# A change to a kernel

A Trainium2 kernel in raw Bass. Each change is traced through the code before it is run; then its result is given, and at the end why.

## The inputs

From the reference program:

~~~python
D_MODEL = 1024
BATCH = 1
SEQ = 512
DEPTH = 2
DEC_BATCH = 8
DEC_SEQ = 16
PAST_LEN = 256
CHUNK = 64
N_A_LAYERS = DEPTH // 2
N_B_LAYERS = DEPTH - N_A_LAYERS
MLSTM_INNER = 2 * D_MODEL
MLSTM_HEADS = 4
MLSTM_HEAD_DIM = MLSTM_INNER // MLSTM_HEADS
QKV_BLOCK = 4
CONV_WIDTH = 4
MLA_HEADS = 8
QK_NOPE_DIM = 128
QK_ROPE_DIM = 64
V_HEAD_DIM = 128
KV_LORA_RANK = 256
Q_LORA_RANK = 384
MLA_GATE_WIDTH = MLA_HEADS * V_HEAD_DIM
MLA_SCALE = 1.0 / math.sqrt(QK_NOPE_DIM + QK_ROPE_DIM)
ROPE_BASE = 10000.0
Q_BLOCK = 128
EPS = 1e-6
kernel_name = "yoco_mlstm_mla_stream_step"
~~~

The reference program's inputs, by name, type and shape:

~~~text
x_prompt: float32 [1, 512, 1024]
x_sample: float32 [8, 16, 1024]
state_mlstm_C: float32 [1, 8, 4, 512, 512]
state_mlstm_n: float32 [1, 8, 4, 512]
state_mlstm_m: float32 [1, 8, 4]
state_mlstm_conv: float32 [1, 8, 3, 2048]
cache_mla_ckv: float32 [8, 256, 256]
cache_mla_kpe: float32 [8, 256, 64]
a_norm_w: float32 [1, 1024]
a_w_in: float32 [1, 1024, 4096]
a_conv_w: float32 [1, 4, 2048]
a_conv_b: float32 [1, 2048]
a_w_q: float32 [1, 512, 4, 4]
a_w_k: float32 [1, 512, 4, 4]
a_w_v: float32 [1, 512, 4, 4]
a_w_gates: float32 [1, 6144, 8]
a_b_gates: float32 [1, 8]
a_outnorm_w: float32 [1, 2048]
a_skip: float32 [1, 2048]
a_w_out: float32 [1, 2048, 1024]
kv_norm_w: float32 [1024]
kv_w_dkv: float32 [1024, 320]
kv_latent_norm_w: float32 [256]
kv_w_uk: float32 [256, 8, 128]
kv_w_uv: float32 [256, 8, 128]
b_norm_w: float32 [1, 1024]
b_w_in: float32 [1, 1024, 1408]
b_q_norm_w: float32 [1, 384]
b_w_uq: float32 [1, 384, 1536]
b_w_out: float32 [1, 1024, 1024]
final_norm_w: float32 [1024]
~~~

## The kernel

This version passes the check below. Parts that the changes do not touch are left out, as marked.

~~~python
import math
from contextlib import ExitStack
import concourse.bass as bass
from concourse import mybir
F32 = mybir.dt.float32
BF16 = mybir.dt.bfloat16
ACT = mybir.ActivationFunctionType
ALU = mybir.AluOpType
AX_X = mybir.AxisListType.X
P = 128
SEQ, STREAMS, STEP, PAST = 512, 8, 16, 256
T = SEQ + STREAMS * STEP
TT = T // P
# ... lines 14 to 19 left out
HEADS, HD = 4, 512
# ... lines 21 to 106 left out
def program(nc, i, o):
    with ExitStack() as ctx:
# ... lines 109 to 117 left out
        bank = [pb(f"bank_{n}", 512) for n in range(4)]
# ... lines 119 to 176 left out
        names = """const_in ones_ready squares root normed tap0 conv_done xc_ready gates_read tail_kept
# ... lines 178 to 184 left out
            bc_mm bc_out m_rows key_turned kz_ready kn_ready q_ready part_ready part_added exp_ready score_mm score_out small_mm small_out upd_mm upd_done pv_mm norm_done turn_mm turn_out pc_mm pc_out y_added weights_summed prod_mm prod_kept prod_sum y_mixed pool_mixed basis_x_ready """.split()
        (const_in, ones_ready, squares, root, normed, tap0, conv_done, xc_ready, gates_read, tail_kept,
# ... lines 187 to 192 left out
         bc_mm, bc_out, m_rows, key_turned, kz_ready, kn_ready, q_ready, part_ready, part_added, exp_ready, score_mm, score_out, small_mm, small_out, upd_mm, upd_done,
# ... lines 194 to 606 left out
        def _(pe):
# ... lines 608 to 735 left out
                product(1, w_mix[s][:, 1], x_mix[:, 1], True, prod_mm)
                pe.wait_ge(A.free[1], c.all(A.free[1]))
                product(2, w_mix[s][:, 0], x_mix[:, 0], True, prod_mm)
            def third_product(n, s):
                if isinstance(n, int) and n == 2:
                    pe.wait_ge(pool_mixed, 5)
                product(3, w_mix[s][:, 2], x_mix[:, 2], True, prod_mm)
            def last_products(n, s):
                pe.wait_ge(prod_kept, c.next(prod_kept))
                product(0, ring[:, 2 * s, lower, :], xh[:, lower, 0:HALF], False, prod_mm)
                pe.wait_ge(prod_sum, c.all(prod_sum, ahead=1))
                product(1, w_mix[s][:, 3], xh[:, lower, HALF:T], True, A.fill[0])
                c.skip(A.free[0])
            def fourth_product(n, s, sums=3):
                pe.wait_ge(w_in[2 * s + 1], c.next(w_in[2 * s + 1], step=16))
                pe.wait_ge(prod_sum, c.all(prod_sum, ahead=sums))
                if isinstance(n, int) and n == 2:
                    pe.wait_ge(pool_mixed, 6)
                product(3, ring[:, 2 * s + 1, lower, :], x_mix[:, 3], False, A.fill[1])
                c.skip(A.free[1])
                c.skip(prod_sum, 4)
            for n in range(NI):
                if n == 2:
                    c.skip(pool_mixed, 2)
                stage_a(n)
            turn_value(0, last_turns[0])
            pe.wait_ge(gates_read, 1)
            for q in (1, 0):
                for a in range(2):
                    last = mm(bank[2 * q + a][0:HEADS, 0:HALF], gsel[:, a, q, :], gate_rows, start=True, stop=True)
                last.then_inc(G.fill[q], c.up(G.fill[q]))
            turn_value(1, last_turns[1])
            pe.wait_ge(A.free[1], c.all(A.free[1]))
            turn_value(2, last_turns[2])
            pe.wait_ge(gates_read, 2)
            for t in range(3, TT):
                turn_value(t, last_turns[t])
            leave(c)
            def turn_keys(h, tiles):
                if tiles[0] == 0:
                    pe.wait_ge(hk_in, 16 * (h + 1))
                    if h:
                        pe.wait_ge(pc_out, KH * h - 1)
                    else:
                        pe.wait_ge(v_done, LAST_TURNED + 3)
                for m in tiles:
                    t = turn_order(h)[m]
                    if h == 0 and m == 1:
                        pe.wait_ge(vs_ready, TT * HEADS - 3)
                    if h == 0 and m == 3:
                        pe.wait_ge(bc_out, 1)
                    if h == 0 and m == 4:
                        pe.wait_ge(G.bfree[0], c.all(G.bfree[0], ahead=1))
                    if h and m == 1:
                        pe.wait_ge(pc_out, KH * h)
                    if h and m >= 2:
                        pe.wait_ge(upd_done, 4 * (STEPS * h - 1) - 5 + m)
                    for q in range(KH):
                        last = nc.tensor.transpose(turn_bank(h, m)[:, q * P:(q + 1) * P], kc[:, q, t * P:(t + 1) * P], ident[:])
                    last.then_inc(key_turned, 1)
            def broadcast_first_m():
                pe.wait_ge(sel_ready, 1)
                pe.wait_ge(kn_ready, 3)
                mm(bank[1][:, :], ones_f[0:HEADS, :], msel[0:HEADS, 0:SEQ], start=True, stop=True)
                mm(small[:, 64:64 + P], ones_f[0:HEADS, :], msel[0:HEADS, SEQ:T], start=True, stop=True)
                mm(small[:, 64 + P:64 + 2 * P], ones_f[0:HEADS, :], wisel[0:HEADS, :],
                   start=True, stop=True).then_inc(bc_mm, 1)
            def keys_of(t):
                return range(t + 1) if t < NP else [NP]
            def weights_of(s, t):
                return pt[:, OFF[s] + (t - s) * P:OFF[s] + (t - s + 1) * P]
            def key_sum(t):
                lhs = ptsum[:, t * P:(t + 1) * P] if 0 < t < NP else weights_of(t, t)
                return mm(small[:, S_DEN + t:S_DEN + t + 1], lhs, ones_f[:, 0:1], start=True, stop=True, skip_group_check=True)
            def old_sum(h, q):
                return mm(small[:, S_NQ:S_NQ + STREAMS], q_t[:, q, :], n_t[:, h, q, :],
                          start=q == 0, stop=q == KH - 1, skip_group_check=True)
            def scores(h, t):
                if t == 0:
                    pe.wait_ge(part_added, keys_added(h))
# ... lines 816 to 821 stand in the diff
                    else:
                        pe.wait_ge(v_done, LAST_TURNED + 2)
                if h and t >= 2:
                    pe.wait_ge(score_out, TT * h + t - 1)
                q0 = t * P
                for q in range(KH):
                    last = mm(score_bank(h, t), k_t[:, q, q0:q0 + P], xc[:, h * KH + q, q0:q0 + WID[t]],
                              start=q == 0, stop=q == KH - 1)
                    if q == KH - 1:
                        last.then_inc(score_mm, 1)
                    if t == 0:
                        old_sum(h, q)
            def small_sums(h):
                if h == 0:
                    pe.wait_ge(bc_out, 1)
                    pe.wait_ge(G.bfree[0], c.all(G.bfree[0], ahead=1))
                    pe.wait_ge(cols_ready, 4)
                pe.wait_ge(score_out, TT * h + 1)
                key_sum(0)
                for t in range(1, NP):
                    pe.wait_ge(weights_summed, (NP - 1) * h + t)
                    key_sum(t)
                pe.wait_ge(score_out, TT * (h + 1))
                key_sum(NP).then_inc(small_mm, 1)
            pe.wait_ge(v_done, LAST_TURNED + 1)
            scores(0, 0)
            turn_keys(0, range(3))
            scores(0, 1)
            broadcast_first_m()
            pe.wait_ge(exp_rows, c.all(exp_rows, ahead=2))
            for q, row in enumerate((a_row, em_row, wu_row)):
                for t in range(TT):
                    at = (q * TT + t) * HEADS
                    last = nc.tensor.transpose(bank[0][:, at:at + HEADS], row[0:HEADS, t * P:(t + 1) * P],
                                               ident[0:HEADS, 0:HEADS])
            at = 3 * TT * HEADS
            last = nc.tensor.transpose(bank[0][:, at:at + HEADS], wi_row[0:HEADS], ident[0:HEADS, 0:HEADS])
            pe.wait_ge(sel_ready, 2)
            op = mm(bank[0][:, DEC_AT:DEC_AT + HEADS * STREAMS], ones_f[0:HEADS, :],
                                decsel[0:HEADS].rearrange("p a b -> p (a b)"), start=True, stop=True)
            op.then_inc(G.bfill[0], c.up(G.bfill[0]))
            pe.wait_ge(gates_read, 3)
            for t in range(2, TT):
                if t == NP:
                    pe.wait_ge(bc_out, 1)
                scores(0, t)
            turn_keys(0, range(3, TT))
            def stream_own(h):
                if h:
                    pe.wait_ge(norm_done, TT * h)
                mm(stream_h, weights_of(NP, NP), v_s[h % 2], start=True, stop=False, skip_group_check=True)
            def step(h, n, turns):
                s = STEPS * h + n
                par, q = divmod(n, KH)
                pe.wait_ge(c_in[s % CS], 16 * (s // CS + 1))
                if n == 0:
                    pe.wait_ge(qm_ready, h + 1)
                    pe.wait_ge(kn_ready, TT + h)
                for g in range(4):
                    rows = slice(32 * g, 32 * g + 32)
                    last = mm(stream_h[rows, :], qm[:, q, par, rows], ct[s % CS][:, g, :], start=False,
                              stop=n == STEPS - 1, skip_group_check=True, tile_position=(0, 32 * g))
                if n == STEPS - 1:
                    last.then_inc(pv_mm, 1)
                if n == 0:
                    pe.wait_ge(kz_ready, 2 * (h + 1))
                if s:
                    pe.wait_ge(upd_done, 4 * s)
                if turns:
                    pe.wait_ge(turn_out, turns)
                if n == STEPS - 1 and h + 1 < HEADS:
                    pe.wait_ge(kn_ready, TT + h + 1)
                    pe.wait_ge(kw_ready, KH * (h + 2))
                for g in range(4):
                    rows = slice(32 * g, 32 * g + 32)
                    mm(bank[g][:, :], kz[h % 2][rows, par, q, :], v_s[h % 2][rows], start=True, stop=True,
                       tile_position=(32 * g, 0)).then_inc(upd_mm, 1)
            def prompt_values(h, t):
                if t == 0:
                    pe.wait_ge(hv_in, 32 * (h + 1))
                if t >= 2:
                    pe.wait_ge(norm_done, TT * h + t - 1)
                for s in keys_of(t):
                    last = mm(pair_bank[t % 2], weights_of(s, t), vh[:, s, :], start=s == 0, stop=s == t)
                last.then_inc(pv_mm, 1)
            def turn(h, t, steps):
                pe.wait_ge(norm_done, TT * h + t + 1)
                pe.wait_ge(upd_done, 4 * steps - 3)
                if TT * h + t:
                    pe.wait_ge(turn_out, TT * h + t)
                for q in range(KH):
                    last = nc.tensor.transpose(bank[0][:, q * P:(q + 1) * P], hn[t % 2][:, q * P:(q + 1) * P], ident[:])
                last.then_inc(turn_mm, 1)
            def prompt_c(h, q, tiles):
                if tiles[0] == 0:
                    if q == 0:
                        pe.wait_ge(kw_ready, KH * (h + 1))
                    if q < 2:
                        pe.wait_ge(norm_done, TT * h + 3 + q)
                    else:
                        pe.wait_ge(pc_out, KH * h + q - 1)
                if q == KH - 1:
                    pe.wait_ge(kwsum_ready, h + 1)
                    pe.wait_ge(small_out, 2 * h + 1)
                for t in tiles:
                    last = mm(pair_bank[q % 2], kh[:, q, t, :], vh[:, t, :], start=t == 0, stop=t == NP - 1)
                    if t == NP - 1:
                        last.then_inc(pc_mm, 1)
                    if q == KH - 1:
                        new_n(h, t)
            def new_n(h, q):
                at = S_NS + q * STREAMS
                mm(small[:, at:at + STREAMS], kh[:, q, NP, :], wb[:, h, :], start=True, stop=True,
                   skip_group_check=True)
                last = mm(small[:, S_NP + q:S_NP + q + 1], kwsum[:, q, :], ones_f[:, 0:1], start=True, stop=True,
                          skip_group_check=True)
                if q == KH - 1:
                    last.then_inc(small_mm, 1)
            def first_out(ks):
                for q in ks:
                    if q == 0:
                        pe.wait_ge(pc_out, KH * HEADS)
                        pe.wait_ge(y_ready, 2 * HEADS - 2)
                    if q == NI - KH:
                        pe.wait_ge(y_ready, 2 * HEADS)
                    if q % KD == 0:
                        pe.wait_ge(w_in[q // KD], c.all(w_in[q // KD], ahead=1, step=16))
                    last = tokens(work[0], ring[:, q // KD, q % KD, :], xc[:, q, :], q == 0, q == NI - 1)
                return last
            early, late = [0, 1], [2, 3]
            for h in range(HEADS):
                s0, t0 = STEPS * h, TT * h
                small_sums(h)
                prompt_values(h, 0)
                stream_own(h)
                step(h, 0, t0)
                prompt_values(h, 1)
                step(h, 1, t0)
                prompt_values(h, 2)
                turn(h, 0, s0 + 2)
                prompt_values(h, 3)
                step(h, 2, t0 + 1)
                prompt_c(h, 0, early)
                turn(h, 1, s0 + 3)
                prompt_c(h, 0, late)
                step(h, 3, t0 + 2)
                prompt_c(h, 1, early)
                turn(h, 2, s0 + 4)
                prompt_c(h, 1, late)
                step(h, 4, t0 + 3)
                prompt_c(h, 2, early)
                turn(h, 3, s0 + 5)
                prompt_c(h, 2, late)
                step(h, 5, t0 + 4)
                prompt_c(h, 3, early + late)
# ... lines 977 to 984 stand in the diff
                    first_out(range(0, 2))
                    step(h, 7, t0 + 4)
                    first_out(range(2, 9))
                    turn(h, NP, s0 + 8)
                    first_out(range(9, NI)).then_inc(C.fill[0], 1)
            pe.wait_ge(norm_done, TT * HEADS)
            pe.wait_ge(small_out, 2 * HEADS)
            for q in range(2):
                c.skip(w_in[q], 1, 16)
            c.skip(C.fill[0])
            c.skip(C.free[0])
            for q in range(NI):
                if q % KD == 0:
                    pe.wait_ge(w_in[2 + q // KD], c.next(w_in[2 + q // KD], step=16))
                last = tokens(work[1], ring[:, 2 + q // KD, q % KD, :], xc[:, q, :], q == 0, q == NI - 1)
            last.then_inc(C.fill[1], c.up(C.fill[1]))
            c.skip(C.free[1])
            def out_block(dst, weights, tokens_of, raised):
                for k in range(KD):
                    last = mm(dst[:, 0:HALF], weights[:, k, :], tokens_of[:, k, :], start=k == 0, stop=k == KD - 1)
                last.then_inc(raised, c.up(raised))
            def out_pair(m):
                first = m == 1
                if first:
                    pe.wait_ge(C.free[0], c.all(C.free[0]))
                else:
                    pe.wait_ge(prod_kept, c.all(prod_kept))
                pe.wait_ge(w_in[0], c.next(w_in[0], step=16))
                out_block(quarter[0], ring[:, 0], xc[:, 0:KD, 0:HALF], prod_mm)
                if first:
                    pe.wait_ge(upd_done, 4 * STEPS * HEADS)
                    pe.wait_ge(turn_out, TT * HEADS)
                else:
                    pe.wait_ge(C.free[1], c.all(C.free[1]))
                pe.wait_ge(w_in[1], c.next(w_in[1], step=16))
                out_block(bank[0], ring[:, 1], xc[:, KD:NI, 0:HALF], prod_mm)
                if first:
                    pe.wait_ge(y_mixed, 4)
                pe.wait_ge(w_in[3], c.next(w_in[3], step=16))
                c.skip(w_in[2], 1, 16)
                out_block(bank[1], ring[:, 3], y_mix[3], prod_mm)
                pe.wait_ge(pool_mixed, c.all(pool_mixed, ahead=3))
                out_block(bank[2], o_mix[1], y_mix[1], prod_mm)
                pe.wait_ge(pool_mixed, c.all(pool_mixed, ahead=4))
                c.skip(pool_mixed, 4)
                out_block(bank[3], o_mix[0], y_mix[0], prod_mm)
                pe.wait_ge(C.free[1], c.all(C.free[1]))
                out_block(quarter[2], o_mix[2], y_mix[2], C.fill[1])
                pe.wait_ge(C.free[0], c.all(C.free[0]))
                out_block(quarter[3], o_mix[3], xc[:, KD:NI, HALF:T], C.fill[0])
                c.skip(prod_kept)
                for s in range(2):
                    c.skip(C.free[s])
            for m in range(1, OUT_PAIRS):
                out_pair(m)
            pe.wait_ge(prod_kept, c.all(prod_kept))
            pe.wait_ge(w_in[0], c.next(w_in[0], step=16))
            for k in out_tile_order:
                pe.wait_ge(normed, c.next(normed))
                last = tokens(work[0], ring[:, 0, k, :], xk[:, k, :], k == out_tile_order[0], k == out_tile_order[-1])
            last.then_inc(Dd.fill[0], c.up(Dd.fill[0]))
            c.skip(Dd.free[0])
            pe.wait_ge(squares_summed, c.next(squares_summed))
            c.skip(squares, KD)
            for a in range(2):
                last = mm(bank[a][:, 0:HALF], ones_f[:], gate[:, 0, a * HALF:(a + 1) * HALF], start=True, stop=True)
            last.then_inc(G.bfill[2], c.up(G.bfill[2]))
            pe.wait_ge(C.free[1], c.all(C.free[1]))
            c.skip(root, 2)
            def weights(slot):
                pe.wait_ge(w_in[slot], c.next(w_in[slot], step=16))
                return lambda k: ring[:, slot, k, :]
            def mean_square(sq_tiles, n):
                pe.wait_ge(squares_summed, c.next(squares_summed))
                c.skip(squares, n)
                for a in range(2):
                    last = mm(bank[a][:, 0:HALF], ones_f[:], sq_tiles[:, 0, a * HALF:(a + 1) * HALF],
                              start=True, stop=True)
                last.then_inc(G.bfill[3], c.up(G.bfill[3]))
            project(Dd, 1, weights(1), xk, KD)
# ... lines 1065 to 1120 left out
            def stage_e(p):
# ... lines 1122 to 1148 left out
                def scores(t):
                    n = (t + 1) * P
                    if t == 0:
                        pe.wait_ge(rotated, c.next(rotated))
                        if p == 0:
                            pe.wait_ge(tok_ready, c.next(tok_ready))
                    for a in range(2):
                        if (due := c.all(E.bfree[a])) is not None:
                            pe.wait_ge(E.bfree[a], due)
                        mm(bank[a][:, 0:n], qn[a][:, t * P:(t + 1) * P], kn[a][:, 0:n], start=True, stop=False)
                    for a in range(2):
                        rows = slice(a * ROPE, (a + 1) * ROPE)
                        op = mm(bank[a][:, 0:n], qpe[rows, t * P:(t + 1) * P], kpe[rows, 0:n], start=False, stop=True,
                                tile_position=(a * ROPE, 0))
                        op.then_inc(E.bfill[a], c.up(E.bfill[a]))
                        c.skip(E.bfree[a])
# ... lines 1165 to 1219 left out
                scores(0)
                filler(8, 3)
                scores(1)
                turn(0)
                filler(6, 3)
                scores(2)
                turn(1)
                filler(4, 2)
                scores(3)
# ... lines 1229 to 1301 left out
        def _(act):
# ... lines 1303 to 1422 left out
            def keep_key(h, m):
# ... lines 1424 to 1426 left out
                raised = kn_ready if h == 0 or m == 0 else kw_ready
                if raised is kn_ready:
# ... lines 1429 to 1462 left out
            def stream_keys(h):
                act.wait_ge(kn_ready, TT + h)
# ... lines 1465 to 1679 left out
        def _(dve):
# ... lines 1681 to 1947 left out
            def weighted_scores(h, t):
                dve.wait_ge(score_mm, TT * h + t + 1)
                dve.wait_ge(exp_ready, TT * h + t + 1)
                own_cols = pt[:, OFF[t]:OFF[t] + WID[t]]
                op = v.tensor_tensor(own_cols, score_bank(h, t), own_cols, ALU.mult)
                op.then_inc(score_out, 1)
            def keep_sums(h):
                dve.wait_ge(small_mm, 2 * h + 1)
                v.tensor_copy(den_s, small[:, 0:16]).then_inc(small_out, 1)
                dve.wait_ge(small_out, 2 * h + 1)
            def statistics(h, t):
                src = pair_bank[t % 2] if t < NP else stream_h
                own, den = tiny[:, t], den_s[:, S_DEN + t:S_DEN + t + 1]
                dve.wait_ge(pv_mm, TT * h + t + 1)
                v.bn_stats(st6[:, t], src).then_inc(dve_own, c.up(dve_own))
                if t == NP:
                    v.tensor_tensor(nqm, den_s[:, S_NQ:S_NQ + STREAMS], wq_mask[:, h], ALU.mult).then_inc(dve_own, c.up(dve_own))
                    dve.wait_ge(dve_own, c.all(dve_own))
                    v.reduce_sum(nq[:, 0:1], nqm, AX_X).then_inc(dve_own, c.up(dve_own))
                    dve.wait_ge(dve_own, c.all(dve_own))
                    v.tensor_tensor(nq[:, 1:2], nq[:, 0:1], den, ALU.add).then_inc(dve_own, c.up(dve_own))
                    dve.wait_ge(dve_own, c.all(dve_own))
                    den = nq[:, 1:2]
                v.scalar_tensor_tensor(own[:, 1:2], den, -1.0, den, ALU.mult, ALU.max).then_inc(dve_own, c.up(dve_own))
                dve.wait_ge(dve_own, c.all(dve_own))
                v.bn_aggr(mv[:, t], st6[:, t]).then_inc(dve_own, c.up(dve_own))
                v.tensor_tensor(own[:, 1:2], own[:, 1:2], cols[:, 1, t, h:h + 1], ALU.max).then_inc(dve_own, c.up(dve_own))
                dve.wait_ge(dve_own, c.all(dve_own))
                v.reciprocal(own[:, 2:3], own[:, 1:2]).then_inc(dve_own, c.up(dve_own))
                dve.wait_ge(dve_own, c.all(dve_own))
                op = v.tensor_scalar(own[:, 4:5], mv[:, t, 1:2], own[:, 2:3], None, ALU.mult)
                op.then_inc(dve_own, c.up(dve_own))
                dve.wait_ge(dve_own, c.all(dve_own))
                op = v.tensor_scalar(own[:, 3:4], own[:, 4:5], own[:, 2:3], EPS, ALU.mult, ALU.add)
                op.then_inc(var_ready, 1)
            def update(h, n):
                s, par = STEPS * h + n, n // KH
                for g in range(4):
                    b = 2 * g + par
                    dve.wait_ge(upd_mm, 4 * s + g + 1)
                    op = v.scalar_tensor_tensor(ct[s % CS][:, g, :], ct[s % CS][:, g, :], decb[:, h, b:b + 1],
                                                bank[g][:, :], ALU.mult, ALU.add)
                    op.then_inc(upd_done, 1)
            def new_n(h):
                op = v.tensor_tensor(n_t[:, h], n_t[:, h],
                                     decb[:, h].unsqueeze(1).to_broadcast([P, KH, STREAMS]), ALU.mult)
                op.then_inc(dve_own, c.up(dve_own))
                dve.wait_ge(dve_own, c.all(dve_own))
                dve.wait_ge(small_mm, 2 * h + 2)
                op = v.tensor_tensor(n_t[:, h], n_t[:, h],
                                     small[:, S_NS:S_NS + KH * STREAMS].rearrange("p (a b) -> p a b", b=STREAMS), ALU.add)
                op.then_inc(dve_own, c.up(dve_own))
                v.tensor_copy(p_n[:, h], small[:, S_NP:S_NP + KH]).then_inc(small_out, 1)
            def add_skip(h, part, tile, chunks=range(KH)):
                dve.wait_ge(turn_out, TT * h + tile + 1)
                for q in chunks:
                    n = h * KH + q
                    raised = y_added if q == KH - 1 else dve_own
                    v.scalar_tensor_tensor(h_t[:, q, part], xc[:, n, part], vec[:, V_SK + n:V_SK + n + 1],
                                           h_t[:, q, part], ALU.mult, ALU.add).then_inc(raised, c.up(raised))
            def head_front(h):
                stream_weights(h)
                weight_args(h)
            dve.wait_ge(bc_out, 1)
            weight_args(0)
            column_masks()
            for t in range(NP):
                weighted_scores(0, t)
            stream_weights(0)
            weighted_scores(0, NP)
            stream_queries(0)
            for h in range(HEADS):
                keep_sums(h)
                statistics(h, 0)
                update(h, 0)
                statistics(h, 1)
                update(h, 1)
                statistics(h, 2)
                statistics(h, 3)
                if h:
                    add_skip(h - 1, slice(SEQ, T), NP)
                update(h, 2)
                update(h, 3)
                update(h, 4)
                add_skip(h, slice(0, SEQ), NP - 1, range(2))
                update(h, 5)
                add_skip(h, slice(0, SEQ), NP - 1, range(2, KH))
                new_n(h)
# ... lines 2036 to 2047 stand in the diff
            add_skip(HEADS - 1, slice(SEQ, T), NP)
            dve.wait_ge(x1_in, c.next(x1_in, step=16))
            for s in range(CS):
                dve.wait_ge(c_out[s], 16 * HEADS * STEPS // CS)
            left, right = slice(0, HALF), slice(HALF, T)
            def mix_y(q, a, b):
                v.tensor_tensor(y_mix[q], a, b, ALU.subtract).then_inc(y_mixed, c.up(y_mixed))
            def scaled_x(n):
                op = v.tensor_scalar(xk[:, n, :], x1[:, n, :], vec[:, V_KN + n:V_KN + n + 1], None, ALU.mult)
                op.then_inc(normed, c.up(normed))
            def out_tile(s):
                dve.wait_ge(C.fill[s], c.next(C.fill[s]))
                x = two(x1[:, s, :])
                v.tensor_tensor(x, x, halves(work[s]), ALU.add).then_inc(C.free[s], c.up(C.free[s]))
                dve.wait_ge(C.free[s], c.all(C.free[s]))
                scaled_x(s)
            dve.wait_ge(y_ready, 2 * HEADS)
            mix_y(0, xc[:, 0:KD, right], xc[:, 0:KD, left])
            dve.wait_ge(y_mixed, 1)
            mix_y(1, xc[:, KD:NI, right], y_mix[0])
            out_tile(0)
            dve.wait_ge(misc_in, 16 * 9)
            dve.wait_ge(y_mixed, 2)
            mix_y(3, xc[:, KD:NI, left], y_mix[1])
            mix_y(2, xc[:, KD:NI, right], xc[:, 0:KD, right])
            out_tile(1)
            def add_to(x, part, raised=None):
                raised = raised or dve_own
                v.tensor_tensor(x, x, part, ALU.add).then_inc(raised, c.up(raised))
            def both(ap):
                return ap.unsqueeze(1).to_broadcast([P, 2, HALF])
            for m in range(1, OUT_PAIRS):
                top_tile, low_tile = x1[:, 2 * m, :], x1[:, 2 * m + 1, :]
                dve.wait_ge(prod_kept, NI - 2 + m)
                add_to(top_tile[:, left], o1_kept)
                dve.wait_ge(prod_mm, out_product(m, SECOND))
                dve.wait_ge(dve_own, c.all(dve_own))
                add_to(top_tile[:, left], bank[0][:, 0:HALF])
                dve.wait_ge(prod_mm, out_product(m, FOURTH))
                add_to(low_tile[:, left], bank[1][:, 0:HALF])
                dve.wait_ge(prod_mm, out_product(m, SIXTH))
                v.tensor_tensor(o2, bank[2][:, 0:HALF], o1_kept, ALU.add).then_inc(dve_own, c.up(dve_own))
                dve.wait_ge(dve_own, c.all(dve_own))
                add_to(low_tile[:, left], o2)
                dve.wait_ge(prod_mm, out_product(m, FIFTH))
                v.tensor_tensor(o4, bank[3][:, 0:HALF], o2, ALU.add).then_inc(dve_own, c.up(dve_own))
                dve.wait_ge(dve_own, c.all(dve_own))
                add_to(x1[:, 2 * m:2 * m + 2, right], both(o4))
                dve.wait_ge(C.fill[1], c.next(C.fill[1]))
                dve.wait_ge(dve_own, c.all(dve_own))
                add_to(two(low_tile), both(quarter[2]), C.free[1])
                dve.wait_ge(C.free[1], c.all(C.free[1]))
                scaled_x(2 * m + 1)
                dve.wait_ge(C.fill[0], c.next(C.fill[0]))
                add_to(top_tile[:, right], quarter[3], C.free[0])
                dve.wait_ge(C.free[0], c.all(C.free[0]))
                scaled_x(2 * m)
            invert(rstd[:])
            for n, dst in enumerate((ckv[:, 0, :], ckv[:, 1, :], pe_raw)):
                w = n % 2
                dve.wait_ge(Dd.fill[w], c.next(Dd.fill[w]))
                op = v.tensor_tensor(two(dst), halves(work[w]), two(rstd[:]), ALU.mult)
                op.then_inc(Dd.free[w], c.up(Dd.free[w]))
                for k in range(4 * n, min(4 * n + 4, KD)):
                    scale_norm(xb, x1, V_BN, rstd[:], k, normed)
            invert(lrstd)
            for k in range(RT):
                scale_norm(ckv, ckv, V_LN, lrstd, k, latents_ready if k == RT - 1 else dve_own)
            dve.wait_ge(misc_in, 16 * 9)
            def rotate(out, done):
                v.tensor_tensor(out, pe_raw, rope_c, ALU.mult).then_inc(dve_own, c.up(dve_own))
                dve.wait_ge(rope_swapped, c.next(rope_swapped))
                v.tensor_tensor(rot, rot, rope_s, ALU.mult).then_inc(dve_own, c.up(dve_own))
                dve.wait_ge(dve_own, c.all(dve_own))
                v.tensor_tensor(out, out, rot, ALU.add).then_inc(done, c.up(done))
            rotate(kpe, rotated)
            invert(qrstd)
            for k in range(QT):
                scale_norm(cq, cq, V_QN, qrstd, k, latents_ready if k == QT - 1 else dve_own)
            def row_max(bufs, b, n, hide=False):
# ... lines 2128 to 2600 left out
    after = token[:, None] > token[None, :]
# ... lines 2602 to 2671 left out
~~~

## The check

Each version is built for the chip and then run in the instruction-level simulator with its race detector on. The run must end, and the outputs must be finite and agree with the reference within bounds. A version can fail by a data race, a semaphore race, a deadlock, NaN or inf, wrong values, a read of memory that it has not written, or a refusal by the build. The simulator fills memory that was never written with NaN and refuses most reads of bytes that still belong to an earlier tile. The race detector takes semaphore waits and drains, with what follows from them, as order. Queue order serves between TensorE's matmuls and transposes, except in the row-tile case below; on another engine it does not order a compute instruction's write after an earlier compute instruction's read, whatever the distance. It also counts as data races, when nothing orders them, two engines on one PSUM bank and 32-partition quadrant, reads included; two matmuls from different row tiles of one tiling mode into one bank and quadrant; and two Pool instructions in which different Q7 cores both read or both write the same 16 partitions, the cores being counted from each operand's start partition. A wait on an engine's compute instruction covers its earlier compute instructions. Most reads of SBUF or PSUM bytes last written under another tensor's name are refused, padding included.

## Change 1, to the kernel above

~~~diff
--- before.py
+++ after.py
@@ -816,6 +816,7 @@
                     pe.wait_ge(q_ready, h + 1)
                     if h:
                         pe.wait_ge(small_out, 2 * h)
+                        pe.wait_ge(kn_ready, TT + h)
                 if t == 1:
                     if h:
                         pe.wait_ge(kw_ready, NP * h + 1)
@@ -977,8 +978,10 @@
                 step(h, 6, t0 + 4)
                 if h + 1 < HEADS:
                     turn_keys(h + 1, range(TT))
+                    scores(h + 1, 0)
+                    scores(h + 1, 1)
                     step(h, 7, t0 + 4)
-                    for t in range(TT):
+                    for t in range(2, TT):
                         scores(h + 1, t)
                     turn(h, NP, s0 + 8)
                 else:
@@ -2036,12 +2039,11 @@
                 update(h, 6)
                 if h + 1 < HEADS:
                     head_front(h + 1)
+                    weighted_scores(h + 1, 0)
+                    weighted_scores(h + 1, 1)
                 update(h, 7)
-                if h + 1 < HEADS:
-                    weighted_scores(h + 1, 0)
                 statistics(h, NP)
                 if h + 1 < HEADS:
-                    weighted_scores(h + 1, 1)
                     stream_queries(h + 1)
                     for t in range(2, TT):
                         weighted_scores(h + 1, t)
~~~

### Trace

1. Hunks in order.
 - `scores`, t == 0, h > 0: adds `pe.wait_ge(kn_ready, TT + h)`.
 - PE head loop: `scores(h + 1, 0)` and `scores(h + 1, 1)` move ahead of `step(h, 7, ...)`; the later loop becomes `range(2, TT)`. Touches `score_bank`, `small`, `score_mm`.
 - DVE head loop: both `weighted_scores(h + 1, 0)` and `(h + 1, 1)` move ahead of `update(h, 7)`, the second also ahead of `statistics(h, NP)`. Touches `pt`, `score_out`.

2. Counts. SEQ 512 and 128 stream tokens give TT = 5, NP = 4. The waits `4 * s` and `4 * STEPS * HEADS`, with `step(h, 7)` as the last step, give STEPS = 8. Each score index still occurs once per head and in ascending order on both engines. Hence `score_mm` and `score_out` keep their meaning: TT*h + t + 1 for tile t.

3. Which banks do the early scores write? `score_bank` and `turn_bank` are not printed, but the waits indicate their reuse. `turn_keys(h + 1)` waits `pc_out` 4(h+1)-1 for m = 0 and 4(h+1) for m = 1, matching `pair_bank[0]` and `pair_bank[1]`. For m = 2, 3, 4 and head 1 it waits `upd_done` 25, 26, 27, the first three updates of step 6, matching banks 0 to 2. Score t = 1 waits `kw_ready` NP*h + 1, and t >= 2 waits for the score two tiles back, consistent with the two pair banks alternating.

4. Does moving score 0 lose an evacuation wait? Formerly `step(h, 7)` supplied `kn_ready >= TT + h + 1` and `kw_ready >= KH*(h + 2)` first. `keep_key` raises `kn_ready` for every head-0 tile and then only for m == 0 of later heads. Head 1 reaches 6, head 2 reaches 7, head 3 reaches 8. The added wait, called with h + 1, asks exactly for 6, 7, 8. The m = 0 tile is therefore out before the score overwrites its bank.

5. Score 1: for head 1 the wait is `kw_ready >= 5`, for head 3 it is 13. Later heads raise `kw_ready` for m = 1 to 4, four per head, and `prompt_c` treats KH*(h + 1) as a full head. Thus 5 is head 1's m = 1 tile, the tile of the other pair bank. The lost wait for all four tiles is needed only by banks 0 to 2, and `step(h, 7)` retains it before writing them.

6. Could `old_sum(h + 1)` overwrite `small` while the DVE needs it? Score 0 waits `small_out >= 2*(h + 1)`. That final increment is `new_n(h)`'s copy out of `small`, issued before `update(h, 6)`; the preceding n_t read precedes it on the DVE. `statistics(h, NP)` reads `den_s`, refreshed only by `keep_sums(h + 1)` later. The partial sum is protected.

7. Does the new order form a cycle between PE and DVE? For h = 0 the PE issues keys of head 1, scores 0 and 1, then step 7. The keys need at most `upd_done` 27, within `update(0, 6)`, which precedes the moved DVE operations. Score 0 needs `small_out` 2, also earlier. The DVE then waits `score_mm` 6 and 7, both raised before step 7. Step 7 needs `upd_done` 28, already supplied. `update(0, 7)` waits `upd_mm` 29 to 32 and `statistics(0, NP)` waits `pv_mm` 5, both from that step. No printed edge runs backward. The same holds at h = 2; h = 3 takes the unchanged branch.

8. Is there a cycle through ACT? `weighted_scores(1, 1)` needs `exp_ready` 7 and now precedes `statistics(0, NP)`, which raises `var_ready`. If ACT placed that exponential behind normalisation of stream tile 0, neither side could proceed. The ACT order, and the producers of `q_ready` and `part_added`, are left out. `head_front(1)` supplies the arguments earlier, so no printed dependency requires this cycle. The risk remains open.

9. Do the moved writes race? The multiply rewrites `pt` columns behind `exp_ready`. Before these columns are reused, `statistics(h, 3)` on the DVE has waited `pv_mm` TT*h + 4, covering the prompt-value reads and, as the Trainium skill says, matmuls complete in program order. `stream_h` is still written by step 7 and read only after its `pv_mm`; `qm` is rewritten by `stream_queries(h + 1)`, still after that statistic. Score 2 follows step 7 and waits `score_out` TT*(h+1) + 1, so the pair bank is read first.

10. No operand, shape or allocation changes. The riskiest new access is score 0 into the bank just used for the m = 0 key transpose, closed by the added `kn_ready` wait. The remaining danger is a hang through unprinted ACT order. The printed lines support a forecast of a pass.

Verdict before the run: it passes the check (chance of passing: 73 in 100).

### Result

The version passed the check.

## Why change 1 passed

A near version failed with a data race:

~~~text
PsumBankConflict: PSUM bank conflict (core 0): PE WRITE(work_a) and the earlier Activation READ(work_a) both use PSUM bank 0, partitions 0-31, and nothing orders them: the earlier instruction is Activation instruction #417 and engine PE is only synchronized with Activation instructions through #416.
Prior Instruction I-4402 : ACT Activation wait:S[key_turned]>=6 out=[dt.float32@arena_set+8192:[[36976, 128], [640, 4], [1, 128]]] in=[dt.float32@work_a_set:[[1024, 128], [1, 512]], 0, 1, 0] func=ActivationFunctionType.Copy  update:S[kn_ready]++1
[cut]
~~~

From that version to this one:

~~~diff
--- before.py
+++ after.py
@@ -817,4 +817,5 @@
                     if h:
                         pe.wait_ge(small_out, 2 * h)
+                        pe.wait_ge(kn_ready, TT + h)
                 if t == 1:
                     if h:
~~~

The easiest place to break is `scores(h + 1, 0)`. It writes the PSUM bank where key tile m = 0 was just transposed, and Activation must first copy that tile out. In the passing kernel `step(h, 7, ...)` came before the scores and waited `pe.wait_ge(kn_ready, TT + h + 1)`. The change moves scores 0 and 1 above that step, so the cover is lost. `pe.wait_ge(kn_ready, TT + h)`, called with h + 1, restores it: head 1 asks for 6, which is five head-0 tiles plus its own m = 0 tile.

The near version lacks only this line. Its message names Activation #417, which waits `key_turned` >= 6, reads `work_a` and raises `kn_ready`; PE's write to `work_a` is ordered only through #416. The remaining waits of score 0, `part_added`, `q_ready` and `small_out`, therefore did not cover that copy. Score 1 keeps its own wait, `kw_ready` NP*h + 1.

The deciding rule, that two engines may not use one PSUM bank and 32-partition quadrant unordered, stands in the check and in the message. The Trainium skill's PSUM page gives the same hazard, with reads included.

On a chip. No chip run of this version is shown, and a pass in the simulator leaves that open.

The trace in hindsight. The forecast was right. Step 4 decided it: the early score 0 loses the `kn_ready` wait of `step(h, 7)`, and the added line asks for exactly 6, 7 and 8. Recounted: `upd_done` 25 to 27 for the keys, 28 before step 7, `upd_mm` 29 to 32, `score_mm` 6 and 7, `kw_ready` 5 and 13.

Steps 3 and 5 inferred the banks from waits, since `score_bank` and `turn_bank` are left out; the near version's message supports the inference for score 0 and `work_a`. Step 8 left open a cycle through the unprinted Activation order, and the pass settles that no such hang arises in the simulator.

To carry over. When matmuls into a PSUM bank are moved ahead of a step, list the waits that step supplied, and check that the moved code still waits for the other engine's last read of that bank.
